# A change to a kernel

A Trainium2 kernel in raw Bass. Each change is traced through the code before it is run; then its result is given, and at the end why.

## The inputs

From the reference program:

~~~python
D_MODEL = 1024
BATCH = 1
SEQ = 128
DEPTH = 2
DEC_BATCH = 1
DEC_SEQ = 256
PAST_LEN = 128
GRID_W = 64
N_EVEN = (DEPTH + 1) // 2
N_ODD = DEPTH // 2
LRU_WIDTH = D_MODEL // 2
LRU_HEADS = 8
LRU_BLOCK = LRU_WIDTH // LRU_HEADS
LRU_C = 8.0
LRU_CONV = 4
SC_WIDTH = D_MODEL // 2
SC_CONV = 3
IN_WIDTH = 2 * LRU_WIDTH + 3 * SC_WIDTH
N_HEADS = 16
HEAD_DIM = D_MODEL // N_HEADS
WIN_R = 8
WIN_C = 16
Q_BLOCK = 128
D_FF = 2816
N_EXPERTS = 8
TOP_K = 2
EPS = 1e-6
NEG_INF = -1e30
kernel_name = "hybrid_diffusion_rglru_shortconv_natten_moe_step"
~~~

The reference program's inputs, by name, type and shape:

~~~text
x_prompt: float32 [1, 128, 1024]
x_sample: float32 [1, 256, 1024]
state_lru: float32 [1, 1, 2, 512]
cache_k: float32 [1, 1, 16, 128, 64]
cache_v: float32 [1, 1, 16, 128, 64]
c: float32 [1, 1024]
c_ctx: float32 [1024]
norm1_g: float32 [2, 1024]
norm2_g: float32 [2, 1024]
w_mod: float32 [2, 1024, 6144]
b_mod: float32 [2, 6144]
w_in: float32 [1, 1024, 2560]
lru_conv_w: float32 [1, 4, 512]
lru_conv_b: float32 [1, 512]
lru_wa: float32 [1, 2, 8, 64, 64]
lru_ba: float32 [1, 2, 512]
lru_wx: float32 [1, 2, 8, 64, 64]
lru_bx: float32 [1, 2, 512]
lru_lam: float32 [1, 2, 512]
sc_conv_w: float32 [1, 3, 512]
sc_conv_b: float32 [1, 512]
w_out: float32 [1, 1024, 1024]
ffn_w_gate: float32 [1, 1024, 2816]
ffn_w_up: float32 [1, 1024, 2816]
ffn_w_down: float32 [1, 2816, 1024]
w_qkv: float32 [1, 1024, 3072]
w_o: float32 [1, 1024, 1024]
rpb: float32 [1, 16, 15, 31]
w_router: float32 [1, 1024, 8]
moe_w_gate: float32 [1, 8, 1024, 2816]
moe_w_up: float32 [1, 8, 1024, 2816]
moe_w_down: float32 [1, 8, 2816, 1024]
final_g: float32 [1024]
~~~

## The kernel

This version passes the check below. Parts that the changes do not touch are left out, as marked.

~~~python
from contextlib import ExitStack
import numpy as np
import concourse.bass as bass
from concourse import mybir
F32 = mybir.dt.float32
F32R = mybir.dt.float32r
I32 = mybir.dt.int32
U32 = mybir.dt.uint32
ALU = mybir.AluOpType
ACT = mybir.ActivationFunctionType
AX_X = mybir.AxisListType.X
P = 128
D = 1024
KC = D // P
T_PROMPT, T_SAMPLE = 128, 256
TILES = (T_PROMPT + T_SAMPLE) // P
# ... lines 17 to 20 left out
LC = LRU_W // P
LRU_C = 8.0
D_FF = 2816
SF = 256
WIDTH = [SF] * (D_FF // SF - 1) + [SF // 2] * 2
# ... lines 26 to 28 left out
EXPERTS = 8
# ... lines 30 to 39 left out
COL = {}
def columns():
    at = 0
    for name, n in (("c", 8), ("c_ctx", 8), ("norm1", 16),
                    ("norm2", 16), ("conv_w", 16), ("conv_b", 4), ("ba", 8), ("bx", 8), ("lam", 8),
                    ("sc_w", 12), ("sc_b", 4), ("state", 8)):
        COL[name] = at
        at += n
    return at
N_COLS = columns()
assert N_COLS <= P
MODS = 6 * D
GROUP = 1024
# ... lines 53 to 59 stand in the diff
WORK = 18560
POOLED = SLOTS * SLOT + UNIT + WORK + 2 * KC * W
E_BLOCKS = [512] * (D_FF // 512) + [D_FF % 512]
BLOCK, E_UNIT = 6, 2048
GU_AT, DN_AT = [0, 4, 10, 16, 22, 28], [8, 14, 20, 26, 32, 34]
E_UNITS = {}
# ... lines 66 to 74 left out
ROUNDS_MAX = EXPERTS * TILES
LIST_ROW, LIST_N, LIST_LAST = ROUNDS_MAX, 2 * ROUNDS_MAX, 2 * ROUNDS_MAX + 1
def shape_constants():
    k = np.zeros((P, N_CONST), np.float32)
    p = np.arange(P)
    k[:, C_ID:C_ID + P] = np.eye(P)
    k[:, C_BEFORE:C_BEFORE + P] = p[:, None] < p[None, :]
    k[:, C_ONES:C_ONES + P] = 1.0
    q, w = ((P - 1 - p) % GRID_W)[:, None], np.arange(GRID_W)[None, :]
    start = np.clip(q - WIN_C // 2, 0, GRID_W - WIN_C)
# ... lines 85 to 93 stand in the diff
        at_ = slice(8 * (t - 1), 8 * t)
        k[:, C_EXP2:][:, at_] = np.arange(8)
        k[:, C_ROW2:][:, at_] = np.arange(8) * (P * TILES) + P * t
# ... lines 97 to 99 left out
def hybrid_step(nc, consts, x_prompt, x_sample, state_lru, cache_k, cache_v, c, c_ctx, norm1_g, norm2_g,
# ... lines 101 to 104 left out
    ctx = ExitStack()
    with ctx:
        def sb(name, shape, dt=F32):
# ... lines 108 to 114 stand in the diff
            ring = first.enter_context(nc.sbuf_tensor("ring", [P, SLOTS, SLOT], F32))
            mod_extra = first.enter_context(nc.sbuf_tensor("mod_extra", [P, UNIT], F32))
            work = first.enter_context(nc.sbuf_tensor("work", [P, WORK], F32))
            xn = first.enter_context(nc.sbuf_tensor("xn", [P, KC * W], F32))
            hn_t = first.enter_context(nc.sbuf_tensor("hn_t", [P, KC, W], F32))
        with ExitStack() as first:
            ring_split = first.enter_context(nc.sbuf_tensor("ring_split", [P, SLOTS, SLOT], F32R))
            extra_split = first.enter_context(nc.sbuf_tensor("extra_split", [P, UNIT], F32R))
            split = first.enter_context(nc.sbuf_tensor("split", [P, 2, 2, KC, 2 * SF], F32R))
            first.enter_context(nc.sbuf_tensor("after_split", [P, WORK - SPLIT], F32))
            hi_x = first.enter_context(nc.sbuf_tensor("hi_x", [P, KC * W], F32R))
            lo_x = first.enter_context(nc.sbuf_tensor("lo_x", [P, KC * W], F32R))
        with ExitStack() as first:
            e_raw = [first.enter_context(nc.sbuf_tensor(f"e_raw{n}", [P, BLOCK, E_UNIT], F32)) for n in range(2)]
            first.enter_context(nc.sbuf_tensor("under_hi", [P, BLOCK * E_UNIT], F32))
            xg = first.enter_context(nc.sbuf_tensor("xg", [P, D], F32))
            first.enter_context(nc.sbuf_tensor("under_x", [P, 2 * D], F32))
            y_out = first.enter_context(nc.sbuf_tensor("y_out", [P, D], F32))
            first.enter_context(nc.sbuf_tensor("under_h", [P, D + 160], F32))
            fin_b = first.enter_context(nc.sbuf_tensor("fin_b", [P, D], F32))
            got = first.enter_context(nc.sbuf_tensor("got", [P, 2, D], F32))
# ... lines 136 to 142 left out
        k_sb = sb("k_sb", [P, N_CONST])
# ... lines 144 to 152 left out
        zeros = route[:, 0:256]
        router = sb("router", [P, KC, EXPERTS])
        assert sum(WIDTH) == D_FF and STEPS % SLOTS == 0 and STEPS % 2 == 0
        def at(off, *dims):
            n = int(np.prod(dims))
            v = work[:, off:off + n]
            if len(dims) == 2:
                v = v.rearrange("p (a b) -> p a b", a=dims[0])
            if len(dims) == 3:
                v = v.rearrange("p (a b c) -> p a b c", a=dims[0], b=dims[1])
            return v
        ident = k_sb[:, C_ID:C_ID + P]
        before = k_sb[:, C_BEFORE:C_BEFORE + P]
        ones = k_sb[:, C_ONES:C_ONES + P]
        xn_tok = xn[:, 0:TILES * D].rearrange("p (t d) -> p t d", t=TILES)
# ... lines 168 to 200 left out
        vc = at(o + D, D)
        p_buf = mod_extra[:, 768:1920].rearrange("p (a b) -> p a b", a=3)
        pt_buf = at(o + 2 * D, 2, 384)
        kc_tok = at(o + 2 * D, D)
        k_out = v_tok[:, 2, :]
        sums = at(o + 3 * D, TILES, HEADS)
        nmx = at(o + 3 * D + 50, 2, 1)
        o_tok = [xn[:, D:2 * D], xn[:, 2 * D:3 * D]]
        assert o + 3 * D + 52 <= WORK
        ffn_buf = at(SPLIT, SF), at(SPLIT + SF, SF)
        hn_hi = hi_x[:, :].rearrange("p (k w) -> p k w", k=KC)
        hn_lo = lo_x[:, :].rearrange("p (k w) -> p k w", k=KC)
        last_row, no_extra, last_at = small[:, 16:17], small[:, 17:18], small[:, 18:24]
        last_hot = [vec_rows[:, 0, :], vec_rows[:, 1, :], cols[:, :]]
# ... lines 215 to 244 stand in the diff
            ("const", "x", "vec", "bd", "cache", "bias", "router"))
        s_vc, s_fin = sem("ld_vc"), sem("ld_fin")
        ring_full = [sem(f"ring_full{s}") for s in range(SLOTS)]
# ... lines 248 to 285 left out
        st_kv = sem("st_kv")
        bias_ok = sem("bias_ok")
        sc_ps, max_ok, p_ok, pt_ps, pt_ok, pv = (sem(n) for n in
# ... lines 289 to 299 stand in the diff
        collected = [sem(f"collected{t}") for t in range(TILES)]
        pos_ok, weights_ok, last_ok = sem("pos_ok"), sem("weights_ok"), sem("last_row_ok")
# ... lines 302 to 311 stand in the diff
        F_O = F_QKV + 6
        F_MOE = F_O + 2
        n_dma = [1] * F_FFN + [2] * STEPS + [1] * (F_MOE - F_QKV)
# ... lines 315 to 405 left out
        for kind, eng, of in (("x", "d", range(4)), ("c", "a", range(1)), ("gate", "a", range(16)), ("c", "a", range(1, 4)),
                              ("b", "a", range(4)), ("v", "d", range(4)), ("g", "a", range(4))):
# ... lines 408 to 410 left out
        for kind, m, _ in items:
# ... lines 412 to 417 left out
        for kind, m, eng in items:
# ... lines 419 to 438 left out
        def _(sp):
# ... lines 440 to 443 left out
            def mod_block(b):
                for n in (2 * b, 2 * b + 1):
                    if n >= 4:
                        sp.wait_ge(mod_used, n - 3)
                    wl, at_ = w_mod[b // 12].rearrange(kview, p=P), b % 12 * 512
# ... lines 449 to 499 left out
            def unit_fill(e, c):
                kind, j, n = E_UNITS[c]
                if kind == "down":
                    f0, nf = 4 * j + n * E_BLOCKS[j] // 256, E_BLOCKS[j] // 256
                    dst, src = by_f(raw(c)), wde[:, bass.ds(e, 1), f0:f0 + nf].rearrange("p e f d -> p (e f) d")
                else:
                    wt = wge if kind == "gate" else wue
                    dst = by_k(raw(c))
                    src = wt[:, bass.ds(e, 1), 4 * n:4 * n + 4, 512 * j:512 * j + E_BLOCKS[j]]\
                        .rearrange("p e k f -> p (e k) f")
                sp.dma_start(dst, src).then_inc(unit_full(c)[0], 16)
# ... lines 511 to 522 left out
            sp.wait_ge(route_ok, 1)
# ... lines 524 to 529 left out
            for t in range(TILES):
                sp.wait_ge(y_fin, t + 1)
                dst = y_prompt[0] if t == 0 else y_sample[0, (t - 1) * P:t * P, :]
                sp.dma_start(dst, finished(t)).then_inc(st_y, 16)
            sp.wait_ge(st_y, 16 * TILES)
        @block.gpsimd
        def _(pool):
            n_chain = [0]
            def ordered(ins):
                n_chain[0] += 1
                ins.then_inc(chain_p, 1)
                pool.wait_ge(chain_p, n_chain[0])
            pool.memset(cond, 0.0).then_inc(cond_zero, 1)
            pool.memset(zeros, 0.0).then_inc(zero_ok, 1)
# ... lines 544 to 548 left out
            for d in range(2):
                for g, wt in enumerate((lru_wa, lru_wx)):
                    for b in range(2):
                        dst = bd[64 * b:64 * b + 64, (2 * d + g) * LC:(2 * d + g + 1) * LC, 64 * b:64 * b + 64]
                        src = wt[0, d].rearrange("(c b) i j -> b i c j", b=2)[b]
                        pool.dma_start(dst, src).then_inc(s_bd, 16)
            pool.dma_start(router[:, :, :], w_router[0].rearrange("(k p) e -> p k e", p=P)).then_inc(s_router, 16)
            bias_rows = b_mod.rearrange("l f -> (l f)")
            for r in range(4):
                at_ = (3 * r + 2) * GROUP
                pool.dma_start(mod_bias, bias_rows[at_:at_ + GROUP].partition_broadcast(2)).then_inc(mod_bias_in, 16)
# ... lines 560 to 563 left out
                pool.dma_start(mod_rows[:, at_:at_ + GROUP], mod_row).then_inc(mod_stored, 16)
            pool.wait_ge(mod_taken, LAST_TAKE)
            for r in range(1, 4):
                c_ = slice(24 * r, 24 * r + 16)
                ins = pool.tensor_tensor(modv[:, c_, :], modv[:, c_, :],
                                         bias_cols[:, c_].unsqueeze(2).to_broadcast([P, 16, 2]), ALU.add)
# ... lines 570 to 596 stand in the diff
                for k in range(2):
                    ordered(pool.tensor_scalar((last_hot[t], got[:, 0, 0:P])[k], k_sb[:, C_IOTA + P:C_IOTA + 2 * P],
                                               last_at[:, 3 * k + t:3 * k + t + 1], w12[:, k, t:t + 1],
                                               ALU.is_equal, ALU.mult))
                ordered(pool.tensor_tensor(last_hot[t], last_hot[t], got[:, 0, 0:P], ALU.add))
# ... lines 602 to 623 stand in the diff
                    ordered(pool.tensor_scalar(v, v, w12[:, k, t:t + 1], None, ALU.mult))
                ordered(pool.tensor_tensor(a, a, b, ALU.add))
                ordered(pool.tensor_tensor(a, a, gate_b[:, min(t, 1), :], ALU.mult))
# ... lines 627 to 629 left out
        def _(act):
            n_chain = [0]
            def ordered(ins):
                n_chain[0] += 1
                ins.then_inc(chain_a, 1)
                act.wait_ge(chain_a, n_chain[0])
            act.dma_start(k_sb[:, :], consts).then_inc(s_const, 16)
# ... lines 637 to 651 left out
            for dst, src in rows:
                act.dma_start(dst, src).then_inc(s_vec, 16)
            act.wait_ge(cond_zero, 1)
            act.wait_ge(zero_ok, 1)
# ... lines 656 to 671 left out
            def mod_out(b):
# ... lines 673 to 675 left out
                act.activation(mod_part[:, b % 2, :], ps[:, 6 + b % 2, :], ACT.Copy).then_inc(mod_copied, 1)
# ... lines 677 to 693 left out
            def norm(n):
# ... lines 695 to 699 left out
                act.activation(xn_tok[:, 1, :], x[:, 1, :], ACT.Copy, scale=stats[:, n, 1:2]).then_inc(xn_act, 1)
# ... lines 701 to 722 left out
            def gate_in(n):
                at_ = (n // 2) * MODS + (3 * (n % 2) + 2) * D
# ... lines 725 to 748 left out
            for n, (kind, m, eng) in enumerate(items):
                if eng == "a":
# ... lines 751 to 755 left out
                    elif kind == "gate":
                        d, g, ch = m // 8, m // 4 % 2, m % 4
                        dst = (gr, gi)[g][d]
                        col = COL[("ba", "bx")[g]] + d * LC + ch
# ... lines 760 to 788 left out
            def tokens_high(n):
# ... lines 790 to 792 left out
                for t in range(TILES):
                    tok = columns_of(n, t)
                    act.activation(hn_hi[:, :, tok], hn_t[:, :, tok], ACT.Copy).then_inc(hx_hi, 1)
            act.wait_ge(y_ok, 2 * LC)
# ... lines 797 to 806 left out
            for j in range(STEPS):
                for k in range(TILES):
                    silu(k, j)
                    act.wait_ge(h_turned, TILES * j + k + 1)
                    act.activation(h_split[:, 0, 0:WIDTH[j] // P, :],
                                   ps[:, 1, 0:WIDTH[j]].rearrange("p (f t) -> p f t", t=P), ACT.Copy).then_inc(ht_hi, 1)
                    if k == 0:
# ... lines 814 to 816 left out
                        for f in range(WIDTH[j] // P):
                            act.activation(down_high(j)[:, f, :], down_raw(slot_of(F_FFN + j), j)[:, f, :],
                                           ACT.Copy).then_inc(down_hi, 1)
# ... lines 820 to 824 left out
            def high(raw, dst):
                act.activation(dst, raw, ACT.Copy).then_inc(qkv_hi, 1)
            for n in range(-4, 16):
                if n >= 0 and n % 2:
                    act.wait_ge(qk_ps, n + 1)
                    m = n % 8
                    if n < 8:
                        act.activation(kk_t[:, m, 0:W], ps[:, n % 6, 0:W], ACT.Copy).then_inc(qk_ok, 1)
# ... lines 833 to 843 left out
            for n in range(4):
# ... lines 845 to 850 left out
                if n == 1:
                    act.wait_ge(kt_ps, 1)
                    act.activation(k_out, ps[:, 6:8, :].rearrange("p a b -> p (a b)"), ACT.Copy).then_inc(kt_ok, 1)
# ... lines 854 to 863 left out
            def value_in(n):
                f, t = n // 3, n % 3
                act.wait_ge(v_ps, 6 * f + 3 + t + 1)
                act.activation(v_tok[:, t, f * 512:(f + 1) * 512], ps[:, n, :], ACT.Copy).then_inc(v_ok, 1)
            value_in(1)
            for u, (t, h) in enumerate(units):
# ... lines 870 to 873 left out
                if u == 4:
                    act.wait_ge(v_ok, 3)
                    act.wait_ge(v_dve_ok, 3)
# ... lines 877 to 883 left out
            norm(3)
            def unit_high(c, of_round):
# ... lines 886 to 910 stand in the diff
                    ins = act.activation(e_x[:, 0, 4 * hf:4 * hf + 4, :],
                                         ps[:, 6 + hf, :].rearrange("p (a b) -> p a b", a=4), ACT.Copy)
# ... lines 913 to 918 stand in the diff
                    act.wait_ge(e_used, i * ROUND + (USED_BASE + u + 1))
                    if u in AFTER_UP:
# ... lines 921 to 923 left out
                    if u in AFTER_TURN:
# ... lines 925 to 927 left out
                        act.activation(e_h[:, 0, 0:w // P, :], ps[:, up_bank(j), 0:w].rearrange("p (f t) -> p f t", t=P),
                                       ACT.Copy).then_inc(ht_hi, 1)
                    if u == TAKE_NEXT and is_last:
                        act.wait_ge(last_ps, 1)
                        act.activation(last_turned, ps[:, 6, 0:TILES * P], ACT.Copy).then_inc(last_t_ok, 1)
# ... lines 933 to 935 left out
                    if u == ROUND - 1:
                        act.wait_ge(y_free, i + 1)
# ... lines 938 to 953 left out
        def _(dve):
            n_chain = [0]
            def ordered(ins):
                n_chain[0] += 1
                ins.then_inc(chain_d, 1)
                dve.wait_ge(chain_d, n_chain[0])
            def col(name, n):
# ... lines 961 to 970 left out
            def norm(n):
# ... lines 972 to 975 left out
                dve.tensor_scalar(st, st, 1.0 / D, EPS, ALU.mult, ALU.add).then_inc(var_ok, 1)
                dve.wait_ge(std_ok, n + 1)
                dve.reciprocal(st, st).then_inc(rms_ok, 1)
                dve.wait_ge(rms_ok, n + 1)
                for t in (0, 2):
                    dve.tensor_scalar(xn_tok[:, t, :], x[:, t, :], stats[:, n, t:t + 1], None, ALU.mult).then_inc(xn_ok, 1)
                if n == 0:
# ... lines 983 to 988 left out
                    dve.tensor_tensor(modv[:, 0:16, :], ps[:, 5, 0:32].rearrange("p (m g) -> p m g", g=2),
                                      bias_cols[:, 0:16].unsqueeze(2).to_broadcast([P, 16, 2]), ALU.add).then_inc(mod_ok, 1)
# ... lines 991 to 1112 left out
            def tokens_low(n):
                dve.wait_ge(nt_done, (n + 1) * KC)
                for t in range(TILES):
                    tok = columns_of(n, t)
                    dve.wait_ge(hx_hi, (n - 1) * TILES + t + 1)
                    dve.tensor_tensor(hn_lo[:, :, tok], hn_t[:, :, tok], hn_hi[:, :, tok].bitcast(F32),
                                      ALU.subtract).then_inc(hx_lo, 1)
# ... lines 1120 to 1129 left out
            for j in range(STEPS):
                for k in range(TILES):
# ... lines 1132 to 1137 left out
                    dve.tensor_tensor(h_split[:, 1, 0:f_n, :], ps[:, 1, 0:WIDTH[j]].rearrange("p (f t) -> p f t", t=P),
                                      h_split[:, 0, 0:f_n, :].bitcast(F32), ALU.subtract).then_inc(ht_ok, 1)
                    if k == 0:
                        s = slot_of(F_FFN + j)
                        for f in range(f_n):
                            dve.wait_ge(down_hi, START[j] // P + f + 1)
                            dve.tensor_tensor(down_low(s, j)[:, f, :], down_raw(s, j)[:, f, :],
                                              down_high(j)[:, f, :].bitcast(F32), ALU.subtract).then_inc(down_lo, 1)
# ... lines 1146 to 1152 left out
            def low(raw, hi, dst, count):
                dve.wait_ge(qkv_hi, count)
                dve.tensor_tensor(dst, raw, hi.bitcast(F32), ALU.subtract).then_inc(qkv_lo, 1)
# ... lines 1156 to 1170 left out
            def value_in(n):
                f, t = n // 3, n % 3
                dve.wait_ge(v_ps, 6 * f + 3 + t + 1)
                dve.tensor_copy(v_tok[:, t, f * 512:(f + 1) * 512], ps[:, n, :]).then_inc(v_dve_ok, 1)
# ... lines 1175 to 1195 left out
            for u, (t, h) in enumerate(units):
# ... lines 1197 to 1200 left out
                dve.tensor_reduce(nmx[:, u % 2, :], ps[:, u % 2, 0:n], AX_X, ALU.max, negate=True).then_inc(max_ok, 1)
# ... lines 1202 to 1215 left out
            dve.wait_ge(st_kv, 32)
            residual(2, lambda t, hf: 3 * hf + t)
            norm(3)
# ... lines 1219 to 1316 stand in the diff
                    c_ = slice(4 * hf, 4 * hf + 4)
                    ins = dve.tensor_tensor(e_x[:, 1, c_, :], ps[:, 6 + hf, :].rearrange("p (a b) -> p a b", a=4),
# ... lines 1319 to 1324 stand in the diff
                        j = AFTER_UP[u]
                        w = E_BLOCKS[j]
                        dve.wait_ge(silu_ok, nth(i, j))
                        dve.tensor_tensor(hidden_buf[:, 0:w], hidden_buf[:, 0:w], ps[:, up_bank(j), 0:w],
                                          ALU.mult).then_inc(h_ok, 1)
                    if u in AFTER_TURN:
# ... lines 1331 to 1333 left out
                        dve.tensor_tensor(e_h[:, 1, 0:w // P, :], ps[:, up_bank(j), 0:w].rearrange("p (f t) -> p f t", t=P),
                                          e_h[:, 0, 0:w // P, :].bitcast(F32), ALU.subtract).then_inc(ht_ok, 1)
                    if u == TAKE_NEXT and not is_last:
                        turned_in(i + 2)
                    if u + BLOCK < ROUND or not is_last:
# ... lines 1339 to 1342 left out
            dve.wait_ge(e_used, last * ROUND + (USED_BASE + ROUND))
            dve.wait_ge(y_free, last + 1)
            dve.tensor_copy(y_out[:, 512:D], ps[:, 3, :]).then_inc(y_last, 1)
# ... lines 1346 to 1351 left out
            def finish(t):
                st = stats[:, 4, t:t + 1]
                dve.wait_ge(ssq_ok, 4 * TILES + t + 1)
                dve.tensor_scalar(st, st, 1.0 / D, EPS, ALU.mult, ALU.add).then_inc(var_ok, 1)
                dve.wait_ge(std_ok, 4 + t + 1)
                dve.reciprocal(st, st).then_inc(rms_ok, 1)
# ... lines 1358 to 1369 left out
        def _(pe):
# ... lines 1371 to 1489 left out
            def down_split(s, j, k):
                last = WIDTH[j] // P - 1
# ... lines 1492 to 1576 left out
            def turn_probs(u):
                if u < 2:
                    pe.wait_ge((v_dve_ok, v_ok)[u], 2)
# ... lines 1580 to 1585 left out
            def values(u):
                t, h = units[u]
                if u == 0:
                    pe.wait_ge(v_dve_ok, 3)
# ... lines 1590 to 1642 left out
            for n in range(6):
                t, hf = n // 2, n % 2
                for k in range(4):
# ... lines 1646 to 1671 stand in the diff
                    ins = turn(ps[:, 6 + c_ // 4, (c_ % 4) * P:(c_ % 4 + 1) * P], xg[:, c_ * P:(c_ + 1) * P])
                ins.then_inc(xg_turned, 1)
            def unit_gate_up(c):
                kind, j, n = E_UNITS[c]
                out = ps[:, gate_bank(j) if kind == "gate" else up_bank(j), 0:E_BLOCKS[j]]
                high, low = by_k(high_part(c)), by_k(low_part(c))
                for kk in range(4):
                    ci = 4 * n + kk
                    for m, (xt, wt) in enumerate(((0, high), (0, low), (1, high))):
# ... lines 1681 to 1683 left out
            def unit_down(c):
# ... lines 1685 to 1687 left out
                for ff in range(nf):
                    f = n * nf + ff
                    for m, (part, wt) in enumerate(((0, high), (0, low), (1, high))):
                        for hf in range(2):
                            ins = pe.matmul(ps[:, 2 + hf, :], e_h[:, part, f, :],
                                            wt[:, ff, hf * 512:(hf + 1) * 512],
                                            start=(j == 0 and f == 0 and m == 0),
# ... lines 1695 to 1700 stand in the diff
                for u in range(ROUND):
                    kind, j, n = E_UNITS[u]
                    pe.wait_ge(lo_ok, i * ROUND + (SPLIT_BASE + u + 1))
                    if kind == "down" and n == 0:
# ... lines 1705 to 1707 left out
                    ins = unit_down(u) if kind == "down" else unit_gate_up(u)
# ... lines 1709 to 1747 left out
    for i, shape in enumerate(_OUTS):
# ... lines 1749 to 1752 left out
~~~

## The check

Each version is built for the chip and then run in the instruction-level simulator with its race detector on. The run must end, and the outputs must be finite and agree with the reference within bounds. A version can fail by a data race, a semaphore race, a deadlock, NaN or inf, wrong values, a read of memory that it has not written, or a refusal by the build. The simulator fills memory that was never written with NaN and refuses most reads of bytes that still belong to an earlier tile. The race detector takes semaphore waits and drains, with what follows from them, as order. Queue order serves between TensorE's matmuls and transposes, except in the row-tile case below; on another engine it does not order a compute instruction's write after an earlier compute instruction's read, whatever the distance. It also counts as data races, when nothing orders them, two engines on one PSUM bank and 32-partition quadrant, reads included; two matmuls from different row tiles of one tiling mode into one bank and quadrant; and two Pool instructions in which different Q7 cores both read or both write the same 16 partitions, the cores being counted from each operand's start partition. A wait on an engine's compute instruction covers its earlier compute instructions. Most reads of SBUF or PSUM bytes last written under another tensor's name are refused, padding included.

## Change 1, to the kernel above

~~~diff
--- before.py
+++ after.py
@@ -53,7 +53,7 @@
 MOD_BLOCKS = 2 * MODS // 512
 LAST_TAKE = 11
 C_ID, C_BEFORE, C_ONES, C_MASK, C_NEG, C_IOTA = 0, 128, 256, 384, 448, 512
-C_TOKEN, C_EXP, C_ROW = C_IOTA + 384, C_IOTA + 387, C_IOTA + 395
+C_EXP, C_ROW = C_IOTA + 2 * P, C_IOTA + 2 * P + 8
 C_EXP2, C_ROW2 = C_ROW + 8, C_ROW + 24
 C_SUM = C_ROW2 + 16
 N_CONST = C_SUM + 2
@@ -85,9 +85,7 @@
     inside = (w >= start) & (w < start + WIN_C)
     k[:, C_MASK:C_MASK + GRID_W] = inside
     k[:, C_NEG:C_NEG + GRID_W] = np.where(inside, 0.0, NEG)
-    k[:, C_IOTA:C_IOTA + 384] = np.arange(384)
-    for t in range(TILES):
-        k[:, C_TOKEN + t] = p + P * t
+    k[:, C_IOTA:C_IOTA + 2 * P] = np.arange(2 * P)
     k[:, C_EXP:C_EXP + 8] = np.arange(8)
     k[:, C_ROW:C_ROW + 8] = np.arange(8) * (P * TILES)
     for t in range(1, TILES):
@@ -108,7 +106,7 @@
             return ctx.enter_context(nc.sbuf_tensor(name, shape, dt))
         def sem(name):
             return ctx.enter_context(nc.semaphore(name))
-        hn_rows = nc.dram_tensor("hn_rows", (P * TILES, D), F32, kind="Internal").ap()
+        x_rows = nc.dram_tensor("x_rows", (EXPERTS * P * TILES, D), F32, kind="Internal").ap()
         mod_rows = nc.dram_tensor("mod_rows", (2, 2 * MODS), F32, kind="Internal").ap()
         y_rows = nc.dram_tensor("y_rows", (EXPERTS * P * TILES + P, D), F32, kind="Internal").ap()
         with ExitStack() as first:
@@ -215,30 +213,25 @@
         last_turned = xg[:, 0:TILES * P]
         def finished(t):
             return e_raw[0][:, t, 0:D]
-        slot_hot = split[:, 1].rearrange("p h k f -> p (h k f)")[:, 0:2 * TILES * 384]\
-            .rearrange("p (e t s) -> p e t s", e=2, t=TILES)
         def routing(off, *dims):
             v = route[:, off:off + int(np.prod(dims))]
             return v.rearrange("p (a b) -> p a b", a=dims[0]) if len(dims) == 2 else v
-        lg, m8, oh1, oh2, mask, rank, rankm, rk_e, pick = (routing(24 * n, TILES, EXPERTS) for n in range(9))
+        lg, m8, oh1, oh2, mask, rk_e = (routing(24 * n, TILES, EXPERTS) for n in range(6))
+        oh12, picked = routing(48, 2 * TILES, EXPERTS), routing(144, 2 * TILES, EXPERTS)
         w12 = routing(216, 2, TILES)
         e12 = routing(222, 2, TILES)
-        pos_f = routing(228, 2, TILES)
-        dv = routing(234, TILES)
-        cnt_f = routing(237, EXPERTS)
-        idx_f = routing(248, 24)
+        pos_f, pos_y, apart, within = (routing(228 + 6 * n, 2 * TILES) for n in range(4))
+        dv = routing(252, TILES)
+        cnt_f = routing(256, EXPERTS)
         hidden_buf = k_sb[:, C_BEFORE:C_BEFORE + 512]
-        assert C_BEFORE + 512 <= C_TOKEN
+        assert C_BEFORE + 512 <= C_IOTA + P
         more = EXPERTS * (TILES - 1)
-        taken, pick_e = at(12288, more, more), at(12288 + more * more, more, more)
-        o = 12288 + 2 * more * more
-        flag, upto, place, list_e, list_row, idx_s, idx_x = (at(o + more * n, more) for n in range(7))
+        taken, pick_e = (got[:, n, 0:more * more].rearrange("p (a b) -> p a b", a=more) for n in range(2))
+        flag, upto, place, list_e, list_row = (got[:, 0, more * (more + n):more * (more + n + 1)] for n in range(5))
         h_split = sb("h_split", [P, 2, 2, P], F32R)
-        token_ids = sb("token_ids", [P, TILES, 2], F32R)
         i8 = sb("i8", [P, TILES, 8], U32)
         pos_i = sb("pos_i", [P, 6], U32)
-        idx_all = sb("idx_all", [P, ROUNDS_MAX + 1], U32)
-        idx_now = sb("idx_now", [P, 1], U32)
+        pos_back = sb("pos_back", [P, 6], U32)
         over = sb("over", [1, 2 * ROUNDS_MAX + 2], I32)
         ps = ctx.enter_context(nc.psum_tensor("ps", [P, 8, 512], F32))
         s_const, s_x, s_vec, s_bd, s_cache, s_bias, s_router = (sem("ld_" + n) for n in
@@ -289,11 +282,10 @@
             ("score_ps", "max_ok", "exp_ok", "prob_turned", "prob_t_ok", "pv_done"))
         on_ok, ot_ps = sem("output_scaled"), sem("output_turned")
         o_ok = sem("o_ok")
-        hk_ps, hk_ok, hk_st = sem("hn_tok_ps"), sem("hn_tok_ok"), sem("hn_tok_stored")
+        hk_ps, hk_ok = sem("hn_tok_ps"), sem("hn_tok_ok")
         lg_ps, mask_ok, rk_ps, rk_ok = sem("logit_ps"), sem("mask_ok"), sem("rank_ps"), sem("rank_ok")
-        hot_ok, hot_used, route_ok = sem("hot_ok"), sem("hot_used"), sem("route_ok")
-        idx_ok, gathered, xg_turned, xgt_d, xgt_a = (sem(n) for n in
-            ("idx_ok", "gathered", "xg_turned", "xg_t_dve", "xg_t_act"))
+        route_ok, scattered, back_ok = sem("route_ok"), sem("rows_scattered"), sem("pos_back_ok")
+        gathered, xg_turned, xgt_d, xgt_a = (sem(n) for n in ("gathered", "xg_turned", "xg_t_dve", "xg_t_act"))
         e_full = [*mod_full, *ring_full, *down_full, sem("unit_full_a"), sem("unit_full_b")]
         e_used = down_used
         y_a, y_st, y_free = sem("y_taken"), sem("y_stored"), sem("y_free")
@@ -302,10 +294,10 @@
         last_hot_ok, last_ps, last_t_ok = sem("last_hot_ok"), sem("last_hot_turned"), sem("last_turned_ok")
         y_last, fin_ps, summed = sem("last_result_ok"), sem("last_product"), sem("others_added")
         y_fin, st_y = sem("y_fin"), sem("st_y")
-        v_dve_ok, hk_dve, top_ok, y_ok = sem("v_dve_ok"), sem("hn_tok_dve"), sem("top_ok"), sem("mixer_y_ok")
+        v_dve_ok, top_ok, y_ok = sem("v_dve_ok"), sem("top_ok"), sem("mixer_y_ok")
         qk_dve = sem("qk_dve_ok")
         exp_v, st_r, pool_go = sem("gate_exp"), sem("state_rows"), sem("pool_go")
-        zero_ok, y_zero = sem("zero_ok"), sem("y_rows_zeroed")
+        zero_ok, rows_zero = sem("zero_ok"), sem("rows_zeroed")
         chain_d, chain_a, chain_p = sem("dve_order"), sem("act_order"), sem("pool_order")
         F_IN, F_OUT, F_FFN = 0, 5, 7
         F_QKV = F_FFN + STEPS
@@ -570,27 +562,27 @@
             ins.then_inc(mod_ok, 1)
             pool.wait_ge(zero_ok, 1)
             pool.wait_ge(h_turned, 2 * TILES)
-            busy = [y_rows[(e * TILES + (e < EXPERTS - 1)) * P:(e + 1) * TILES * P, :] for e in range(EXPERTS)]
-            for dst in (*busy, y_rows[EXPERTS * TILES * P:, :]):
+            slots = [x_rows[e * TILES * P:(e + 1) * TILES * P, :] for e in range(EXPERTS)]
+            for dst in (*slots, y_rows[EXPERTS * TILES * P:, :]):
                 dst = dst.rearrange("(p r) (q f) -> p (r q) f", p=P, f=256)
-                pool.dma_start(dst, zeros.unsqueeze(1).to_broadcast([P, dst.shape[1], 256])).then_inc(y_zero, 16)
+                pool.dma_start(dst, zeros.unsqueeze(1).to_broadcast([P, dst.shape[1], 256])).then_inc(rows_zero, 16)
             pool.wait_ge(s_bias, 16 * 2 * HEADS)
             outside = k_sb[:, C_NEG:C_NEG + GRID_W].unsqueeze(1).to_broadcast([P, HEADS * 6, GRID_W])
             pool.tensor_tensor(bias, bias, outside, ALU.add).then_inc(bias_ok, 1)
+            pool.wait_ge(rows_zero, 16 * (EXPERTS + 1))
+            pool.wait_ge(pos_ok, 1)
+            for t in range(TILES):
+                pool.wait_ge(hk_ok, 2 * (t + 1))
+                for k in range(2):
+                    pool.indirect_dma_start(
+                        out=x_rows, out_offset=bass.IndirectOffsetOnAxis(ap=pos_i[:, 3 * k + t:3 * k + t + 1], axis=0),
+                        in_=xn_tok[:, t, :], in_offset=None,
+                    ).then_inc(scattered, 16)
+            pool.wait_ge(scattered, 16 * 2 * TILES)
+            pool.dma_start(xg[:, :], x_rows[0:P, :]).then_inc(gathered, 16)
+            pool.sem_inc(y_free, 1)
             pool.wait_ge(route_ok, 1)
-            pool.wait_ge(hk_st, 16 * TILES)
             last = pool.value_load(over[0:1, LIST_LAST:LIST_LAST + 1], min_val=EXPERTS - 1, max_val=ROUNDS_MAX - 1)
-            def gather(col, count):
-                pool.tensor_copy(idx_now[:, 0:1], idx_all[:, col]).then_inc(idx_ok, 1)
-                pool.wait_ge(idx_ok, count)
-                pool.sem_inc(pool_go, 1)
-                pool.indirect_dma_start(
-                    out=xg[:, :], out_offset=None, in_=hn_rows,
-                    in_offset=bass.IndirectOffsetOnAxis(ap=idx_now[:, 0:1], axis=0),
-                ).then_inc(gathered, 16)
-            gather(slice(0, 1), 1)
-            pool.wait_ge(y_zero, 16 * (EXPERTS + 1))
-            pool.sem_inc(y_free, 1)
             pool.wait_ge(last_ok, 1)
             pool.wait_ge(weights_ok, 1)
             for t in range(TILES):
@@ -602,22 +594,25 @@
             pool.sem_inc(last_hot_ok, 1)
             with pool.Fori(0, last) as i:
                 row = pool.value_load(over[0:1, bass.ds(i + LIST_ROW, 1)], min_val=0, max_val=EXPERTS * P * TILES - P)
+                row_next = pool.value_load(over[0:1, bass.ds(i + (LIST_ROW + 1), 1)], min_val=0,
+                                           max_val=EXPERTS * P * TILES - P)
                 pool.wait_ge(gathered, i * 16 + 16)
                 pool.wait_ge(xg_turned, i + 1)
-                gather(bass.ds(i + 1, 1), i + 2)
+                pool.sem_inc(pool_go, 1)
+                pool.dma_start(xg[:, :], x_rows[bass.ds(row_next, P), :]).then_inc(gathered, 16)
                 pool.wait_ge(y_a, i * 2 + 4)
                 pool.sem_inc(pool_go, 1)
                 pool.dma_start(y_rows[bass.ds(row, P), :], y_out[:, :]).then_inc(y_st, 16)
                 pool.wait_ge(y_st, i * 16 + 16)
                 pool.sem_inc(y_free, 1)
-            pool.wait_ge(pos_ok, 1)
+            pool.wait_ge(back_ok, 1)
             pool.wait_ge(gb_ok, 32 * 4)
             for t in range(TILES):
                 a, b = got[:, 0, :], got[:, 1, :]
                 for k in range(2):
                     pool.indirect_dma_start(
                         out=got[:, k, :], out_offset=None, in_=y_rows,
-                        in_offset=bass.IndirectOffsetOnAxis(ap=pos_i[:, 3 * k + t:3 * k + t + 1], axis=0),
+                        in_offset=bass.IndirectOffsetOnAxis(ap=pos_back[:, 3 * k + t:3 * k + t + 1], axis=0),
                     ).then_inc(collected[t], 16)
                 pool.wait_ge(collected[t], 16 * 2)
                 for k, v in enumerate((a, b)):
@@ -886,25 +881,18 @@
                 at_, value = unit_full(c)
                 act.wait_ge(at_, of_round * (16 * SLOT_FILLS) + value)
                 act.activation(high_part(c), raw(c), ACT.Copy).then_inc(hi_ok, 1)
-            for u in range(2):
+            for u in range(4):
                 unit_high(u, 0)
             for n in range(6):
-                if n % 2:
-                    act.wait_ge(hk_ps, n + 1)
-                    t, hf = n // 2, n % 2
-                    act.activation(xn_tok[:, t, hf * 512:(hf + 1) * 512], ps[:, n, :], ACT.Copy).then_inc(hk_ok, 1)
-                    act.wait_ge(hk_ok, t + 1)
-                    act.wait_ge(hk_dve, t + 1)
-                    act.dma_start(hn_rows[t * P:(t + 1) * P, :], xn_tok[:, t, :]).then_inc(hk_st, 16)
-            act.wait_ge(hk_st, 16 * TILES)
+                act.wait_ge(hk_ps, n + 1)
+                t, hf = n // 2, n % 2
+                act.activation(xn_tok[:, t, hf * 512:(hf + 1) * 512], ps[:, n, :], ACT.Copy).then_inc(hk_ok, 1)
             act.dma_start(fin_b[:, :], final_g.partition_broadcast(P)).then_inc(s_fin, 16)
+            for u in range(4, BLOCK):
+                unit_high(u, 0)
             act.wait_ge(top_ok, 1)
             act.activation(dv, dv, ACT.Exp).then_inc(exp_v, 1)
             gate_in(3)
-            act.wait_ge(route_ok, 1)
-            for u in range(2, BLOCK):
-                unit_high(u, 0)
-            last = act.value_load(over[0:1, LIST_LAST:LIST_LAST + 1], min_val=EXPERTS - 1, max_val=ROUNDS_MAX - 1)
             def turned_in(count):
                 act.wait_ge(xg_turned, count)
                 for hf in range(2):
@@ -913,6 +901,8 @@
                 ins.then_inc(xgt_a, 1)
             turned_in(1)
             act.sem_inc(y_a, 2)
+            act.wait_ge(route_ok, 1)
+            last = act.value_load(over[0:1, LIST_LAST:LIST_LAST + 1], min_val=EXPERTS - 1, max_val=ROUNDS_MAX - 1)
             def one_round(i, is_last):
                 act.activation(small[0:1, 24:25], k_sb[0:1, 0:1], ACT.Silu)
                 for u in range(ROUND):
@@ -1219,98 +1209,54 @@
             def unit_low(c, of_round):
                 dve.wait_ge(hi_ok, of_round * ROUND + (SPLIT_BASE + c + 1))
                 dve.tensor_tensor(low_part(c), raw(c), high_part(c).bitcast(F32), ALU.subtract).then_inc(lo_ok, 1)
-            for u in range(2):
+            for u in range(4):
                 unit_low(u, 0)
-            for n in range(0, 6, 2):
-                dve.wait_ge(hk_ps, n + 1)
-                t, hf = n // 2, n % 2
-                dve.tensor_copy(xn_tok[:, t, hf * 512:(hf + 1) * 512], ps[:, n, :]).then_inc(hk_dve, 1)
             dve.wait_ge(lg_ps, 1)
-            dve.wait_ge(y_zero, 16 * (EXPERTS + 1))
+            dve.wait_ge(rows_zero, 16 * (EXPERTS + 1))
             ordered(dve.tensor_copy(lg, ps[:, 6, 0:24].rearrange("p (t e) -> p t e", t=TILES)))
             for t in range(TILES):
                 ordered(dve.max(m8[:, t, :], lg[:, t, :]))
                 ordered(dve.max_index(i8[:, t, :], m8[:, t, :], lg[:, t, :]))
             dve.tensor_tensor(dv, m8[:, :, 1], m8[:, :, 0], ALU.subtract).then_inc(top_ok, 1)
-            experts = k_sb[:, C_EXP:C_EXP + 8].unsqueeze(1).to_broadcast([P, TILES, EXPERTS])
-            for k, oh in enumerate((oh1, oh2)):
-                ordered(dve.tensor_copy(e12[:, k, :], i8[:, :, k]))
-                ordered(dve.tensor_tensor(oh, experts, e12[:, k, :].unsqueeze(2).to_broadcast([P, TILES, EXPERTS]),
-                                          ALU.is_equal))
+            ordered(dve.tensor_copy(e12, i8[:, :, 0:2].rearrange("p t k -> p k t")))
+            ordered(dve.tensor_tensor(oh12, k_sb[:, C_EXP:C_EXP + 8].unsqueeze(1).to_broadcast([P, 2 * TILES, EXPERTS]),
+                                      e12.rearrange("p k t -> p (k t)").unsqueeze(2)
+                                      .to_broadcast([P, 2 * TILES, EXPERTS]), ALU.is_equal))
             dve.tensor_tensor(mask, oh1, oh2, ALU.add).then_inc(mask_ok, 1)
             dve.wait_ge(rk_ps, 1)
-            ordered(dve.tensor_copy(rank, ps[:, 7, 0:24].rearrange("p (t e) -> p t e", t=TILES)))
-            dve.tensor_copy(token_ids[:, :, :], k_sb[:, C_TOKEN:C_TOKEN + TILES].unsqueeze(2)
-                            .to_broadcast([P, TILES, 2]))
-            dve.tensor_copy(cnt_f, ps[:, 7, 24:32]).then_inc(rk_ok, 1)
-            ordered(dve.scalar_tensor_tensor(out=rankm, in0=rank, scalar=1.0, in1=mask, op0=ALU.add, op1=ALU.mult))
-            ordered(dve.tensor_scalar(rankm, rankm, -1.0, None, ALU.add))
-            for e in range(EXPERTS):
-                if e >= 2:
-                    dve.wait_ge(hot_used, e - 1)
-                for t in range(TILES):
-                    dve.tensor_scalar(slot_hot[:, e % 2, t, :], k_sb[:, C_IOTA:C_IOTA + 384], rankm[:, t, e:e + 1],
-                                      None, ALU.is_equal).then_inc(hot_ok, 1)
-                if e == 2:
-                    rows_e = k_sb[:, C_ROW:C_ROW + 8].unsqueeze(1).to_broadcast([P, TILES, EXPERTS])
-                    ordered(dve.tensor_tensor(rk_e, rank, rows_e, ALU.add))
-                if e in (3, 4):
-                    k, oh = e - 3, (oh1, oh2)[e - 3]
-                    ordered(dve.tensor_tensor(pick, oh, rk_e, ALU.mult))
-                    ordered(dve.tensor_reduce(pos_f[:, k, :], pick, AX_X, ALU.add))
-                if e == 5:
-                    dve.wait_ge(rk_ok, 1)
-                    ordered(dve.memset(over[:, :], 0))
-                    for t in range(TILES - 1):
-                        ordered(dve.tensor_scalar(flag[:, 8 * t:8 * t + 8], cnt_f, P * (t + 1) + 0.5, None, ALU.is_gt))
-                    ordered(dve.tensor_tensor_scan(upto, ones[:, 0:more], flag, 0.0, ALU.mult, ALU.add))
-                    ordered(dve.scalar_tensor_tensor(out=place, in0=upto, scalar=float(EXPERTS), in1=flag,
-                                                     op0=ALU.add, op1=ALU.mult))
-                    ordered(dve.tensor_scalar(place, place, -1.0, None, ALU.add))
-                    nth_round = k_sb[:, C_IOTA + EXPERTS:C_IOTA + ROUNDS_MAX]
-                    ordered(dve.tensor_tensor(taken, place.unsqueeze(1).to_broadcast([P, more, more]),
-                                              nth_round.unsqueeze(2).to_broadcast([P, more, more]), ALU.is_equal))
-                if e in (6, 7):
-                    at_, to = ((C_EXP2, list_e), (C_ROW2, list_row))[e - 6]
-                    ordered(dve.tensor_tensor(pick_e, taken, k_sb[:, at_:at_ + more].unsqueeze(1)
-                                              .to_broadcast([P, more, more]), ALU.mult))
-                    ordered(dve.tensor_reduce(to, pick_e, AX_X, ALU.add))
-                if e == 7:
-                    ordered(dve.tensor_copy(over[0:1, 0:EXPERTS], k_sb[0:1, C_EXP:C_EXP + 8]))
-                    ordered(dve.tensor_copy(over[0:1, EXPERTS:ROUNDS_MAX], list_e[0:1, :]))
-                    ordered(dve.tensor_copy(over[0:1, LIST_ROW:LIST_ROW + 8], k_sb[0:1, C_ROW:C_ROW + 8]))
-                    ordered(dve.tensor_copy(over[0:1, LIST_ROW + 8:LIST_N], list_row[0:1, :]))
-                    ordered(dve.tensor_scalar(over[0:1, LIST_N:LIST_N + 1], upto[0:1, more - 1:more], float(EXPERTS), None,
-                                              ALU.add))
-                    ordered(dve.tensor_scalar(over[0:1, LIST_LAST:LIST_LAST + 1], upto[0:1, more - 1:more],
-                                              float(EXPERTS - 1), None, ALU.add))
-                    n_extra = upto[:, more - 1:more]
-                    ordered(dve.scalar_tensor_tensor(out=flag, in0=k_sb[:, C_IOTA + 1:C_IOTA + 1 + more], scalar=n_extra,
-                                                     in1=list_row, op0=ALU.is_equal, op1=ALU.mult))
-                    ordered(dve.tensor_reduce(last_row, flag, AX_X, ALU.add))
-                    ordered(dve.tensor_scalar(no_extra, n_extra, 0.5, float((EXPERTS - 1) * TILES * P), ALU.is_lt, ALU.mult))
-                    ordered(dve.tensor_tensor(last_row, last_row, no_extra, ALU.add))
-                    ordered(dve.tensor_scalar(last_row, last_row, -float(P), None, ALU.add))
-                    dve.tensor_scalar(last_at, pos_f.rearrange("p k t -> p (k t)"), last_row, None,
-                                      ALU.subtract).then_inc(last_ok, 1)
-                    ordered(dve.memset(idx_all[:, :], 0))
-            dve.wait_ge(hot_used, EXPERTS)
-            ordered(dve.tensor_copy(idx_f, ps[:, 7, 64:112:2]))
-            by_chunk = idx_f.rearrange("p (e c) -> p c e", c=TILES)
-            ordered(dve.tensor_copy(idx_all[:, 0:EXPERTS], by_chunk[:, 0, :]))
-            ordered(dve.tensor_copy(idx_s.rearrange("p (c e) -> p c e", e=EXPERTS), by_chunk[:, 1:TILES, :]))
-            ordered(dve.tensor_tensor(pick_e, taken, idx_s.unsqueeze(1).to_broadcast([P, more, more]), ALU.mult))
-            ordered(dve.tensor_reduce(idx_x, pick_e, AX_X, ALU.add))
-            ordered(dve.tensor_copy(idx_all[:, EXPERTS:ROUNDS_MAX], idx_x))
+            ordered(dve.tensor_tensor(rk_e, ps[:, 7, 0:24].rearrange("p (t e) -> p t e", t=TILES),
+                                      k_sb[:, C_ROW:C_ROW + 8].unsqueeze(1).to_broadcast([P, TILES, EXPERTS]), ALU.add))
+            for k, oh in enumerate((oh1, oh2)):
+                ordered(dve.tensor_tensor(picked[:, 3 * k:3 * k + 3, :], oh, rk_e, ALU.mult))
+            ordered(dve.tensor_reduce(pos_f, picked, AX_X, ALU.add))
+            dve.tensor_copy(pos_i[:, :], pos_f).then_inc(pos_ok, 1)
+            dve.wait_ge(hk_ps, 2 * TILES)
+            ordered(dve.tensor_copy(cnt_f, ps[:, 7, 24:32]))
+            ordered(dve.memset(over[:, :], 0))
+            for t in range(TILES - 1):
+                ordered(dve.tensor_scalar(flag[:, 8 * t:8 * t + 8], cnt_f, P * (t + 1) + 0.5, None, ALU.is_gt))
+            ordered(dve.tensor_tensor_scan(upto, ones[:, 0:more], flag, 0.0, ALU.mult, ALU.add))
+            ordered(dve.scalar_tensor_tensor(out=place, in0=upto, scalar=float(EXPERTS), in1=flag,
+                                             op0=ALU.add, op1=ALU.mult))
+            ordered(dve.tensor_scalar(place, place, -1.0, None, ALU.add))
+            nth_round = k_sb[:, C_IOTA + EXPERTS:C_IOTA + ROUNDS_MAX]
+            ordered(dve.tensor_tensor(taken, place.unsqueeze(1).to_broadcast([P, more, more]),
+                                      nth_round.unsqueeze(2).to_broadcast([P, more, more]), ALU.is_equal))
+            for at_, to in ((C_EXP2, list_e), (C_ROW2, list_row)):
+                ordered(dve.tensor_tensor(pick_e, taken, k_sb[:, at_:at_ + more].unsqueeze(1)
+                                          .to_broadcast([P, more, more]), ALU.mult))
+                ordered(dve.tensor_reduce(to, pick_e, AX_X, ALU.add))
+            ordered(dve.tensor_copy(over[0:1, 0:EXPERTS], k_sb[0:1, C_EXP:C_EXP + 8]))
+            ordered(dve.tensor_copy(over[0:1, EXPERTS:ROUNDS_MAX], list_e[0:1, :]))
+            ordered(dve.tensor_copy(over[0:1, LIST_ROW:LIST_ROW + 8], k_sb[0:1, C_ROW:C_ROW + 8]))
+            ordered(dve.tensor_copy(over[0:1, LIST_ROW + 8:LIST_N], list_row[0:1, :]))
+            ordered(dve.tensor_scalar(over[0:1, LIST_N:LIST_N + 1], upto[0:1, more - 1:more], float(EXPERTS), None,
+                                      ALU.add))
+            ordered(dve.tensor_scalar(over[0:1, LIST_LAST:LIST_LAST + 1], upto[0:1, more - 1:more],
+                                      float(EXPERTS - 1), None, ALU.add))
             dve.sem_inc(route_ok, 1)
-            dve.tensor_copy(pos_i[:, :], pos_f.rearrange("p k t -> p (k t)")).then_inc(pos_ok, 1)
-            dve.wait_ge(exp_v, 1)
-            ordered(dve.tensor_scalar(w12[:, 0, :], dv, 1.0, None, ALU.add))
-            ordered(dve.reciprocal(w12[:, 0, :], w12[:, 0, :]))
-            dve.tensor_tensor(w12[:, 1, :], w12[:, 0, :], dv, ALU.mult).then_inc(weights_ok, 1)
-            for u in range(2, BLOCK):
+            for u in range(4, BLOCK):
                 unit_low(u, 0)
-            last = dve.value_load(over[0:1, LIST_LAST:LIST_LAST + 1], min_val=EXPERTS - 1, max_val=ROUNDS_MAX - 1)
             def turned_in(count):
                 dve.wait_ge(xgt_a, count)
                 for hf in range(2):
@@ -1319,6 +1265,28 @@
                                             e_x[:, 0, c_, :].bitcast(F32), ALU.subtract)
                 ins.then_inc(xgt_d, 1)
             turned_in(1)
+            n_extra = upto[:, more - 1:more]
+            ordered(dve.scalar_tensor_tensor(out=flag, in0=k_sb[:, C_IOTA + 1:C_IOTA + 1 + more], scalar=n_extra,
+                                             in1=list_row, op0=ALU.is_equal, op1=ALU.mult))
+            ordered(dve.tensor_reduce(last_row, flag, AX_X, ALU.add))
+            ordered(dve.tensor_scalar(no_extra, n_extra, 0.5, float((EXPERTS - 1) * TILES * P), ALU.is_lt, ALU.mult))
+            ordered(dve.tensor_tensor(last_row, last_row, no_extra, ALU.add))
+            ordered(dve.tensor_scalar(last_row, last_row, -float(P), None, ALU.add))
+            ordered(dve.tensor_scalar(last_at, pos_f, last_row, None, ALU.subtract))
+            ordered(dve.tensor_scalar(within, last_at, float(P), None, ALU.is_ge))
+            ordered(dve.scalar_tensor_tensor(out=within, in0=last_at, scalar=float(2 * P), in1=within,
+                                             op0=ALU.is_lt, op1=ALU.mult))
+            ordered(dve.scalar_tensor_tensor(out=apart, in0=pos_f, scalar=-float(EXPERTS * TILES * P), in1=within,
+                                             op0=ALU.add, op1=ALU.mult))
+            ordered(dve.tensor_tensor(pos_y, pos_f, apart, ALU.subtract))
+            dve.tensor_copy(pos_back[:, :], pos_y).then_inc(back_ok, 1)
+            dve.wait_ge(exp_v, 1)
+            ordered(dve.tensor_scalar(w12[:, 0, :], dv, 1.0, None, ALU.add))
+            ordered(dve.reciprocal(w12[:, 0, :], w12[:, 0, :]))
+            ordered(dve.tensor_tensor(w12[:, 1, :], w12[:, 0, :], dv, ALU.mult))
+            dve.sem_inc(last_ok, 1)
+            dve.sem_inc(weights_ok, 1)
+            last = dve.value_load(over[0:1, LIST_LAST:LIST_LAST + 1], min_val=EXPERTS - 1, max_val=ROUNDS_MAX - 1)
             def one_round(i, is_last):
                 for u in range(ROUND):
                     if u in AFTER_UP:
@@ -1646,26 +1614,14 @@
                     ins = turn(ps[:, n, k * P:(k + 1) * P], hn_t[:, 4 * hf + k, TOK[t]:TOK[t] + P])
                 ins.then_inc(hk_ps, 1)
             pe.wait_ge(mask_ok, 1)
-            for t in range(TILES):
-                for b in range(t + 1):
-                    pe.matmul(ps[:, 7, t * 8:(t + 1) * 8], before if b == t else ones, mask[:, b, :],
-                              start=(b == 0), stop=(b == t))
+            marks = mask.rearrange("p t e -> p (t e)")
+            pe.matmul(ps[:, 7, 0:24], before, marks, start=True, stop=False)
+            pe.matmul(ps[:, 7, 8:24], ones, marks[:, 0:16], start=False, stop=False)
+            pe.matmul(ps[:, 7, 16:24], ones, marks[:, 0:8], start=False, stop=True)
             for b in range(TILES):
                 ins = pe.matmul(ps[:, 7, 24:32], ones, mask[:, b, :], start=(b == 0), stop=(b == TILES - 1))
             ins.then_inc(rk_ps, 1)
-            pe.wait_ge(rk_ok, 1)
-            for e in range(EXPERTS):
-                pe.wait_ge(hot_ok, TILES * (e + 1))
-                for ch in range(TILES):
-                    for t in range(ch, TILES):
-                        o = 64 + 2 * (TILES * e + ch)
-                        ins = pe.matmul(ps[:, 7, o:o + 2], slot_hot[:, e % 2, t, ch * P:(ch + 1) * P],
-                                        token_ids[:, t, :],
-                                        start=(t == ch), stop=(t == TILES - 1))
-                ins.then_inc(hot_used, 1)
-            pe.wait_ge(hk_dve, 3)
-            pe.wait_ge(hk_ok, 3)
-            pe.wait_ge(route_ok, 1)
+            pe.wait_ge(hk_ok, 2 * TILES)
             def turn_gathered(count):
                 pe.wait_ge(gathered, count)
                 for c_ in range(KC):
@@ -1695,6 +1651,7 @@
                                             stop=(j == len(E_BLOCKS) - 1 and f == 2 * nf - 1 and m == 2))
                 return ins
             turn_gathered(16)
+            pe.wait_ge(route_ok, 1)
             last = pe.value_load(over[0:1, LIST_LAST:LIST_LAST + 1], min_val=EXPERTS - 1, max_val=ROUNDS_MAX - 1)
             def one_round(i, is_last):
                 pe.wait_ge(xgt_d, i + 1)
~~~

### Trace

1. The hunks, in order.
- Constants: C_IOTA keeps 256 columns (512 to 767), C_TOKEN goes, C_EXP and C_ROW move down.
- DRAM: `x_rows` (3072 rows) replaces `hn_rows`.
- Views: `slot_hot`, `token_ids`, `idx_*` go. `oh12`, `picked`, `pos_y`, `apart`, `within`, `pos_back` come. `taken`, `pick_e`, `flag` and the rest move from `work` to `got`.
- Semaphores: `hk_st`, `hk_dve`, `hot_*`, `idx_ok` go. `scattered`, `back_ok`, `rows_zero` come.
- Pool: zeroes `x_rows` and the tail of `y_rows`, scatters six times, loads `xg`; the loop loads by `row_next`.
- ACT: copies all six banks 0 to 5; `route_ok` is waited on after `turned_in(1)`.
- DVE: shorter routing; the last-row arithmetic now comes after `turned_in(1)`.
- PE: three rank matmuls into bank 7; `route_ok` is waited on after `turn_gathered(16)`.

2. Constants. C_EXP = 768, C_ROW = 776, C_EXP2 = 784, C_ROW2 = 800, C_SUM = 816. `last_hot` reads C_IOTA+128 to C_IOTA+255, columns 640 to 767, all filled. The expert columns start at 768. `hidden_buf` is `k_sb[:, 128:640]`, and the assert gives 640 <= 640. Columns 512 to 639 of the iota are therefore still under `hidden_buf`; step 8 comes back to this.

3. Are all rows of `x_rows` and `y_rows` written before they are read? Each slot has 384 rows, viewed as 128 by 12 by 256, and eight slots cover 0 to 3071. The tail 3072 to 3199 makes the ninth DMA, and `rows_zero` reaches 144, which Pool awaits before the scatters. Rounds 0 to last-1 store their `y_rows`. A position in the last round has `last_at` in [128, 256), so `within` = 1, `apart` = pos - 3072 and `pos_y` = 3072, a zeroed row. Other positions keep their row, whose round exists because the count exceeds P*c + 0.5. The values hold.

4. Scatters. Within one DMA each token has its own rank in an expert, so indices are unique, as the Trainium skill's DMA page demands. The six DMAs hit disjoint rows: rank runs over all tokens and a token's two experts differ. `xn_tok[:, t, :]` is covered by `hk_ok` at 2, 4, 6. Whether the detector takes exact rows is not shown. Does the `xg` load overwrite a source? Even if it overlays `xn_tok`, `pool.wait_ge(scattered, 96)` stands before it.

5. Rank matmuls. `before` over 24 columns with start=True, then `ones` onto 8:24 with `marks[:, 0:16]`, then onto 16:24 with `marks[:, 0:8]`. Tile 1 gets mask 0; tile 2 gets mask 1 and then mask 0. Correct. The count group at 24:32 starts after the first group is finished, so clearing the bits does no harm.

6. Bank 7 readers. DVE reads `ps[:, 7, 0:24]` in an ordered instruction, reduces, then does `dve.tensor_copy(pos_i[:, :], pos_f).then_inc(pos_ok, 1)`. After that comes `dve.wait_ge(hk_ps, 2 * TILES)` and `ordered(dve.tensor_copy(cnt_f, ps[:, 7, 24:32]))`. The count read is thus later than the increment of `pos_ok`.
Who writes bank 7 next? PE in `turn_gathered(16)`: c_ = 0 to 3 go to bank 6, c_ = 4 to 7 to bank 7, all 512 columns and all partitions. Its waits are `pe.wait_ge(hk_ok, 6)` and `pe.wait_ge(gathered, 16)`.

7. Does either wait cover the count read? `hk_ok` comes from ACT copies that need `hk_ps` and high parts; the printed code there waits for nothing from DVE after `pos_ok`. `gathered` comes from Pool after `rows_zero`, `pos_ok` = 1, `hk_ok` and `scattered`. `pos_ok` covers DVE up to the `pos_i` copy, not the next instruction. The old PE code had `pe.wait_ge(rk_ok, 1)` and `pe.wait_ge(route_ok, 1)` ahead of the turns. The first is removed and the second now follows `turn_gathered(16)`. The DVE wait on `hk_ps` orders PE before DVE, the wrong direction. So the DVE read of bank 7 and the PE write of bank 7, at columns 24:32 too (inside c_ = 4), have no order. The PSUM page calls any two engines on one bank and quadrant a collision. The scatter's DMA time makes an actual overlap unlikely, but time is not order for the detector.

8. The iota under `hidden_buf`. After `turned_in(1)`, whose last instruction increments `xgt_d`, DVE reads `k_sb[:, C_IOTA + 1:C_IOTA + 1 + more]`, columns 513 to 528. In round 0, PE goes on with `xgt_d` >= 1, `lo_ok` and `route_ok`, all given before that read. Then the silu of block j = 0 writes `hidden_buf[:, 0:512]`, columns 128 to 639. The silu's own lines are left out, but its operand is PE's gate product. DVE's first product of the round comes after the silu. In the old code this read preceded the first `xgt_d`. From the printed lines, it is a second unordered pair: DVE read against ACT write.

9. `got` as DVE scratch. `taken` is at 0:256 of row 0, the five lists at 256:336, `pick_e` in row 1. Pool's use of `got[:, 0, 0:P]` waits on `last_ok` and `weights_ok`, incremented after ordered instructions. What else lies under `got` is left out. Each value is written before it is read.

10. Loop. At i = 0 Pool waits `gathered` 16 and `xg_turned` 1, then loads round 1. At i = last-1 it loads row `last`, which is in the list. PE's turn for each round has its load. `y_free` has its first increment before the loop. `i8` to `e12` is a converting copy, and `last_at` takes a [P, 1] scalar; both are legal. No deadlock appears: ACT and DVE reach `turned_in(1)` through PE's turn, which needs no later work of theirs.

11. Weighing. The arithmetic, zeroing and counts hold. The bank 7 pair is unordered on every schedule and is met first; the `k_sb` pair comes later. Neither would change values at likely timings, so the forecast is a data race, reported first on PSUM bank 7 between the `cnt_f` copy and the transposes of `xg`.

Verdict before the run: it fails with a data race (chance of passing: 6 in 100).

### Result

The version failed with a data race.

~~~text
PsumBankConflict: PSUM bank conflict (core 0): PE WRITE(ps) and the earlier DVE READ(ps) both use PSUM bank 7, partitions 0-31, and nothing orders them: the earlier instruction is DVE instruction #503 and engine PE is only synchronized with DVE instructions through #502.
Prior Instruction I-3223 : DVE TensorCopy wait:S[hn_tok_ps]>=6 out=[dt.float32@route_set+256:[[288, 128], [1, 8]]] in=[dt.float32@ps_set+3608:[[4096, 128], [1, 8]]]  update:S[dve_order]++1
Current Instruction I-7329 :  PE Matmult out=[dt.float32@ps_set+3584:[[4096, 128], [1, 128]]] in=[dt.float32@k_sb_set:[[818, 128], [1, 128]], dt.float32@xg_set+512:[[1024, 128], [1, 128]]] start_tensor_calc=True stop_tensor_calc=True is_transpose=True tile_size=(128, 128) tile_position=(0, 0) 
~~~

## Trying a fix

Steps 6 and 7 found it: DVE #503 is the `cnt_f` copy, and PE reaches only #502, the `pos_i` copy, through `pos_ok`. The count read belongs before that increment. Step 8's `k_sb` read needs the same ordering ahead of `xgt_d`.

~~~diff
--- before.py
+++ after.py
@@ -1230,7 +1230,7 @@
                 ordered(dve.tensor_tensor(picked[:, 3 * k:3 * k + 3, :], oh, rk_e, ALU.mult))
             ordered(dve.tensor_reduce(pos_f, picked, AX_X, ALU.add))
+            ordered(dve.tensor_copy(cnt_f, ps[:, 7, 24:32]))
             dve.tensor_copy(pos_i[:, :], pos_f).then_inc(pos_ok, 1)
             dve.wait_ge(hk_ps, 2 * TILES)
-            ordered(dve.tensor_copy(cnt_f, ps[:, 7, 24:32]))
             ordered(dve.memset(over[:, :], 0))
             for t in range(TILES - 1):
@@ -1265,8 +1265,8 @@
                                             e_x[:, 0, c_, :].bitcast(F32), ALU.subtract)
                 ins.then_inc(xgt_d, 1)
-            turned_in(1)
             n_extra = upto[:, more - 1:more]
             ordered(dve.scalar_tensor_tensor(out=flag, in0=k_sb[:, C_IOTA + 1:C_IOTA + 1 + more], scalar=n_extra,
                                              in1=list_row, op0=ALU.is_equal, op1=ALU.mult))
+            turned_in(1)
             ordered(dve.tensor_reduce(last_row, flag, AX_X, ALU.add))
             ordered(dve.tensor_scalar(no_extra, n_extra, 0.5, float((EXPERTS - 1) * TILES * P), ALU.is_lt, ALU.mult))
~~~

The count read now precedes `pos_ok`, so the path through Pool's scatters and `gathered` covers it before PE turns `xg`. `rk_ps` already covers its PSUM data, and `cnt_f` lies in `route`, outside `got`. The iota read now precedes `xgt_d`, hence the first gate product and its silu. No semaphore count changes, and neither move needs a later event. The remaining risk is a third fault under left-out overlays or in the scatters; passing is likelier than not. Chance of passing: 80 in 100.

The patched version passed the check.

The pass confirms that placing the count copy before `pos_ok` supplies the missing order (the patched version was not run on a chip). This cures the reported race. The scatters now also await that copy, and the scatter scheme stays. The `flag` move was not tested alone, and its claim about the silu rests on left-out lines, so that second race is likely but not proven.

## Why change 1 failed

The deciding rule, from the check's text and the Trainium skill's PSUM page, is that two engines on one bank and quadrant need an order, reads included. In the original kernel the count copy itself carried `rk_ok`, which PE awaited, and PE's wait for `route_ok` also stood before the transposes.

On a chip such an overlap raises `PSUM_COLLISION`, and colliding reads mostly get wrong data. Here, however, the last scatters and the `xg` load, each with roughly 2 µs of fixed cost, stand between the last `hk_ps` and the transposes. An actual overlap is improbable but not excluded by any wait (not run).

The trace in hindsight. The forecast before the run was right, and steps 6 and 7 decided it. The result settles that PE's left-out code adds no order that covers the count read.

The failing run stops before it could show step 8, the iota read against the silu into `hidden_buf`, which rests partly on left-out silu lines. It is likely real. The patched version puts the `flag` read before `turned_in(1)`, but it passed with both moves together, so no run shows that this one was needed. The pass also shows that the check finds no fault in the scatters of step 4 or in the use of `got` in step 9, which the trace had left partly open.

To carry over. When a semaphore wait is removed or moved below a PSUM write, list every earlier read and write of the same bank and quadrant by another engine. Check that the remaining waits, directly or through other engines, cover each of them: the increment must sit on that access or on something ordered after it, not one instruction before it.
